# A change to a kernel

A Trainium2 kernel in raw Bass. Each change is traced through the code before it is run; then its result is given, and at the end why.

## The inputs

From the reference program:

~~~python
D_MODEL = 2048
BATCH = 1
SEQ = 512
DEPTH = 1
CHUNK = 64
SB_BLOCK = 128
N_MEM = 256
D_MIX = D_MODEL
N_GROUPS = 4
GROUP_WIDTH = D_MIX // N_GROUPS
N_GROUP_HEADS = 4
HEAD_DIM = GROUP_WIDTH // N_GROUP_HEADS
GLA_DK = HEAD_DIM // 2
GLA_LOWRANK = 16
GLA_NORMALIZER = 16.0
DN_CONV = 4
ROPE_THETA = 10000.0
N_CROSS_HEADS = 4
CROSS_HEAD_DIM = D_MODEL // N_CROSS_HEADS
D_FF = 4 * D_MODEL
NORM_EPS = 1e-6
RET_COLS = (GROUP_WIDTH, GROUP_WIDTH, GROUP_WIDTH, GROUP_WIDTH)
GLA_COLS = (N_GROUP_HEADS * GLA_DK, N_GROUP_HEADS * GLA_DK, GROUP_WIDTH, GROUP_WIDTH, GLA_LOWRANK)
SB_COLS = (GROUP_WIDTH, GROUP_WIDTH, GROUP_WIDTH)
DN_COLS = (3 * GROUP_WIDTH, GROUP_WIDTH, N_GROUP_HEADS, N_GROUP_HEADS)
IN_SPLITS = RET_COLS + GLA_COLS + SB_COLS + DN_COLS
D_IN = sum(IN_SPLITS)
kernel_name = "hybrid_parallel_group_streaming_encoder"
_drawn_inputs = setup_inputs
def setup_inputs(seed: int = 0) -> dict:
    key = jax.random.key(seed)
    ks = jax.random.split(key, 21)
    f32 = jnp.float32
    nrm = lambda k, shape, scale: jax.random.normal(k, shape, f32) * scale
    gain = lambda k, shape: 1.0 + 0.02 * jax.random.normal(k, shape, f32)
    offset = jax.random.randint(ks[2], (BATCH, 1), 0, 4096, dtype=jnp.int32)
    positions = offset + jnp.arange(SEQ, dtype=jnp.int32)[None, :]
    dt0 = jnp.exp(jax.random.uniform(ks[9], (DEPTH, N_GROUP_HEADS), f32,
                                     minval=math.log(1e-3), maxval=math.log(1e-1)))
    return {
        "x": jax.random.normal(ks[0], (BATCH, SEQ, D_MODEL), f32),
        "mem": jax.random.normal(ks[1], (BATCH, N_MEM, D_MODEL), f32),
        "positions": positions,
        "ln_mix": gain(ks[3], (DEPTH, D_MODEL)),
        "w_in": nrm(ks[4], (DEPTH, D_MODEL, D_IN), D_MODEL ** -0.5),
        "gla_w_up": nrm(ks[5], (DEPTH, GLA_LOWRANK, N_GROUP_HEADS * GLA_DK), GLA_LOWRANK ** -0.5),
        "gla_b_up": nrm(ks[6], (DEPTH, N_GROUP_HEADS * GLA_DK), 0.02),
        "dn_conv_w": nrm(ks[7], (DEPTH, DN_CONV, 3 * GROUP_WIDTH), DN_CONV ** -0.5),
        "dn_a_log": jnp.log(jax.random.uniform(ks[8], (DEPTH, N_GROUP_HEADS), f32, minval=1.0, maxval=16.0)),
        "dn_dt_bias": dt0 + jnp.log(-jnp.expm1(-dt0)),
        "mix_head_norm": gain(ks[10], (DEPTH, D_MIX)),
        "w_mix_out": nrm(ks[11], (DEPTH, D_MIX, D_MODEL), D_MIX ** -0.5),
        "ln_cross": gain(ks[12], (DEPTH, D_MODEL)),
        "ln_mem": gain(ks[13], (DEPTH, D_MODEL)),
        "w_cross_q": nrm(ks[14], (DEPTH, D_MODEL, D_MODEL), D_MODEL ** -0.5),
        "w_cross_kv": nrm(ks[15], (DEPTH, D_MODEL, 2 * D_MODEL), D_MODEL ** -0.5),
        "w_cross_o": nrm(ks[16], (DEPTH, D_MODEL, D_MODEL), D_MODEL ** -0.5),
        "ln_mlp": gain(ks[17], (DEPTH, D_MODEL)),
        "w_mlp_up": nrm(ks[18], (DEPTH, D_MODEL, D_FF), D_MODEL ** -0.5),
        "w_mlp_down": nrm(ks[19], (DEPTH, D_FF, D_MODEL), D_FF ** -0.5),
        "ln_final": gain(ks[20], (D_MODEL,)),
    }
def setup_inputs(seed=0):
    import zlib
    import numpy as np
    out = dict(_drawn_inputs(seed))
    spreads = {}
    factors = {'ln_mix': 2.877,
     'gla_b_up': 8.0,
     'mix_head_norm': 4.556,
     'ln_cross': 8.0,
     'ln_mem': 8.0,
     'ln_mlp': 10.645,
     'ln_final': 8.301}
    for name, (base, spread) in spreads.items():
        noise = np.random.default_rng([zlib.crc32(name.encode()), seed]).standard_normal(out[name].shape)
        drawn = base * np.exp(spread * noise) if base else spread * noise
        out[name] = __import__('jax').numpy.asarray(drawn.astype(out[name].dtype))
    for name, factor in factors.items():
        out[name] = (out[name] * factor).astype(out[name].dtype)
    return out
~~~

## The kernel

This version passes the check below. Parts that the changes do not touch are left out, as marked.

~~~python
import math
from contextlib import ExitStack
import concourse.bass as bass
from concourse import mybir
F32 = mybir.dt.float32
F32R = mybir.dt.float32r
I32 = mybir.dt.int32
ALU = mybir.AluOpType
ACT = mybir.ActivationFunctionType
AX = mybir.AxisListType
P = 128
EPS = 1e-6
HOP, SEG = "hop", "segment"
# ... lines 14 to 20 left out
    def at(self, d=0):
# ... lines 22 to 33 left out
class Chain:
    def __init__(self, eng, sem):
        self.eng, self.sem, self.count = eng, sem, Count()
    def put(self, ins):
        ins.then_inc(self.sem, 1)
        self.count.step()
    def sync(self):
        self.eng.wait_ge(self.sem, self.count.at())
    def link(self, ins):
        self.put(ins)
        self.sync()
# ... lines 45 to 50 left out
special_in vec_in small_in pos_in slab_hi slab_lo slab_mul slab_out consts heads_done x_in2 x_in3
# ... lines 52 to 54 left out
dn_inv dn_qk dn_dd dn_dt dn_masked dn_at dn_pair dn_tok dn_x dn_zero dn_ct dn_u dn_uev dn_v dn_uw dn_uwev dn_eg
# ... lines 56 to 62 left out
def build(nc, x_cols, mem_cols, positions, w_in, gla_w_up, dn_a_log, dn_dt_bias,
          w_mix_out, w_cross_q, w_cross_kv, w_cross_o, w_small, vec_cols, conv_cols,
          w_mlp_up, w_mlp_down, ln_final, inv_freq, out, park="Internal"):
    D, S = x_cols.shape
    NMEM = mem_cols.shape[1]
    KT, NT, MT = D // P, S // P, NMEM // P
# ... lines 69 to 97 left out
    C_BUP = CONV * 3 * NH
    C_N = C_BUP + 2
    KV0 = 1 + 4 * NH + 4 * NH + 6 * NH // 2 + 6 * NH // 2
# ... lines 101 to 106 stand in the diff
    w_cqt_v, w_co_v = (w[0].rearrange("(h d p) n -> p h d n", d=NH, p=P) for w in (w_cross_q, w_cross_o))
    w_dn_v = w_mlp_down[0].rearrange("(c j e p) n -> e p c j n", j=HM, e=2, p=P)
    def dram(name, shape):
# ... lines 110 to 115 left out
    with ExitStack() as ctx:
        def alloc(scope):
            return lambda name, shape, dt=F32: scope.enter_context(nc.sbuf_tensor(name, shape, dt))
        on = {name: ctx.enter_context(nc.semaphore(name)) for name in SEMS}
# ... lines 120 to 130 left out
        M = [ctx.enter_context(nc.psum_tensor(f"mix_ps{j}", [P, S], F32)) for j in range(6)]
# ... lines 132 to 140 left out
        sb = alloc(ctx)
# ... lines 142 to 145 left out
        with ExitStack() as scope:
            sb = alloc(scope)
            stage = sb("stage", [P, 2, 6, S])
            rows = sb("rows", [P, S])
# ... lines 150 to 159 left out
        sb = alloc(ctx)
# ... lines 161 to 164 left out
        sb = alloc(ctx)
# ... lines 166 to 178 left out
        sb = alloc(ctx)
# ... lines 180 to 182 left out
        ident = sb("ident", [P, P])
# ... lines 184 to 192 left out
        sb = alloc(mix)
        tri_round = sb("tri_round", [P, P], F32R)
        tri_incl = sb("tri_incl", [P, P])
# ... lines 196 to 201 stand in the diff
            sb("mixers_below", [P, 20 * S])
            oacc = sb("oacc", [P, S])
        sb = alloc(mix)
# ... lines 205 to 221 left out
        with ExitStack() as scope:
# ... lines 223 to 229 left out
            dn_lt = sb("dn_lt", [P, S])
            dn_at = sb("dn_at", [P, S])
            dn_ctt = sb("dn_ctt", [P, 2, S])
            dn_xx = sb("dn_xx", [P, S])
            dn_xt = sb("dn_xt", [P, S])
# ... lines 235 to 245 stand in the diff
            b_all = sb("b_all", [P, 2, S])
            gla_t = sb("gla_t", [P, 2, S])
            restart = sb("restart", [P, S])
# ... lines 249 to 281 left out
        sb = alloc(ctx)
# ... lines 283 to 314 left out
        FINAL_ORDER = [(2, 0), (3, 0), (2, 1), (3, 1), (0, 0), (1, 0), (0, 1), (1, 1)]
        SUM_AT = {T1: 0, T2: 2, T3: 4, T4: 6}
        def halves_of(t, n, which):
# ... lines 318 to 325 stand in the diff
        def score_ps(j):
            bank, at = SC[j]
# ... lines 328 to 330 left out
        def _(sp):
# ... lines 332 to 471 left out
        def _(pool):
            chain = Chain(pool, on["pool_chain"])
            pool.dma_start(convs[:], conv_cols).then_inc(on["vec_in"], 16)
            chain.put(nc.gpsimd.memset(ident[:], 0.0))
            chain.put(nc.gpsimd.memset(ones[:], 1.0))
            chain.put(nc.gpsimd.memset(eps_col[:], EPS))
            chain.sync()
            nc.gpsimd.affine_select(out=ident[:], in_=ident[:], compare_op=ALU.not_equal, fill=1.0, base=0,
                                    pattern=[[-1, P]], channel_multiplier=1).then_inc(on["consts"], 1)
# ... lines 481 to 488 left out
            def triangle(t, sign, base, op):
                chain.link(nc.gpsimd.memset(t.bitcast(F32), 1.0))
                chain.put(nc.gpsimd.affine_select(out=t, in_=t.bitcast(F32), compare_op=op, fill=0.0, base=base,
                                                  pattern=[[-sign, P]], channel_multiplier=sign))
            triangle(tri_round[:], 1, 0, ALU.is_ge)
            chain.put(nc.gpsimd.memset(ones_round[:].bitcast(F32), 1.0))
            triangle(tri_incl[:], -1, 0, ALU.is_ge)
            triangle(tri_strict[:], -1, 0, ALU.is_gt)
            for n, h in enumerate(LEVELS):
                nb = P // (2 * h)
                chain.link(nc.gpsimd.memset(lvl_mask[:, n], 0.0))
                upper = lvl_mask[:, n].rearrange("p (b two h) -> p b two h", two=2, h=h)[:, :, 1, :]
                chain.link(nc.gpsimd.memset(upper, 1.0))
                chain.link(nc.gpsimd.affine_select(out=upper, in_=upper, compare_op=ALU.is_ge, fill=0.0, base=0,
                                                   pattern=[[-2 * h, nb], [0, h]], channel_multiplier=1))
                chain.put(nc.gpsimd.affine_select(out=upper, in_=upper, compare_op=ALU.is_ge, fill=0.0, base=h - 1,
                                                  pattern=[[2 * h, nb], [0, h]], channel_multiplier=-1))
            chain.sync()
            nc.gpsimd.memset(cols[0:1, 31:32], 0.0).then_inc(on["consts"], 1)
            pool.dma_start(pos_row[:], positions).then_inc(on["pos_in"], 16)
            pool.dma_start(freq_col[:], inv_freq).then_inc(on["pos_in"], 16)
# ... lines 510 to 515 stand in the diff
                slot = heads.first % 2
                pool.dma_start(y_park[bass.ds(tile, 1), :, :].rearrange("a p s -> p a s"),
                               ytile[:, slot:slot + 1, :]).then_inc(y_parked[slot], 16)
# ... lines 519 to 531 left out
            with pool.Fori(0, NH // 2) as i:
                slabs.enter(i, 8)
                heads.enter(i, 2)
# ... lines 535 to 553 stand in the diff
            slabs.leave(NH // 2)
            heads.leave(NH // 2)
            for par in range(2):
# ... lines 557 to 607 left out
            def sum_squares(park=False, squared=xsq):
                for k in range(KT):
# ... lines 610 to 615 left out
                    else:
                        pool.wait_ge(on["xacc_ready"], squares.at())
                        ins = nc.gpsimd.tensor_tensor(xacc[:], xacc[:], squared[:, k % 2], ALU.add)
# ... lines 619 to 630 left out
            def sum_hidden(p, buf):
# ... lines 632 to 636 left out
                nc.gpsimd.tensor_tensor(s4, a12, s2, ALU.subtract).then_inc(on["u_summed"], 1)
# ... lines 638 to 662 left out
            pool.dma_start(b12[:].rearrange("p j n -> p (j n)"),
                           ln_final.rearrange("(a d) -> a d", a=1).broadcast_to([P, D])).then_inc(on["vec_in"], 16)
# ... lines 665 to 673 left out
        def _(pe):
            slabs, act, act_out, heads, levels = Count(), Count(), Count(), Count(), Count()
            mm = nc.tensor.matmul
# ... lines 677 to 708 left out
            def turn(dst, src, done, n=NT):
                for t in range(n):
                    last = nc.tensor.transpose(dst[:, t * P:(t + 1) * P], src(t), ident[:])
# ... lines 712 to 714 left out
            def norm_sum():
                pe.wait_ge(on["sq_ready"], heads.at(1))
                mm(M[1][:], ones[:], sq[:], start=True, stop=True).then_inc(on["norm_sum"], 1)
            def scores(k, q, done):
                for j in range(NT):
                    last = mm(score_ps(j), k[:, j * P:(j + 1) * P], q[:, j * P:S], start=True, stop=True)
                last.then_inc(on[done], 1)
            def attend(weights):
                pe.wait_ge(on["vtok_ready"], heads.at(1))
                for j in range(NT):
                    last = mm(M[0][:, j * P:S], vtok[:, j], packed(weights, j), start=j == 0, stop=j == NT - 1)
                last.then_inc(on["o_ready"], 1)
            pe.wait_ge(on["consts"], 1)
            def opening_total():
                for _ in range(11):
                    yield HOP
                pe.wait_ge(on["o_add"], KT)
                mm(M[0][:], ones[:], oacc[:], start=True, stop=True).then_inc(on["opening_pe"], 1)
                yield SEG
            def tables():
                pe.wait_ge(on["opening_dve"], 1)
                pe.wait_ge(on["opening_act"], 1)
                mm(M[0][:], ones[0:1, :], pos_rowf[:], start=True, stop=True).then_inc(on["opening_pe"], 1)
# ... lines 738 to 740 left out
                for n, r in enumerate((BETA, DECAY)):
                    for t in range(NT):
                        last = nc.tensor.transpose(M[1 + n][:, t * NH:(t + 1) * NH], rows[r:r + NH, t * P:(t + 1) * P],
                                                   ident[r:r + NH, r:r + NH])
# ... lines 745 to 764 left out
            def delta_norms(hd):
                for n, t in enumerate((dn_gb, dn_dt)):
                    pe.wait_ge(on["dn_sq"], hd * 2 + (n + 1))
                    mm(M[n][:], ones[:], t[:], start=True, stop=True).then_inc(on["dn_l2"], 1)
# ... lines 769 to 774 left out
            def delta(par, hd):
# ... lines 776 to 780 left out
                for n, half in enumerate((slice(P // 2, P), slice(0, P // 2))):
                    last = mm(M[n][:], ones_round[half, :], dn_rows[half, :], start=True, stop=True)
# ... lines 783 to 787 left out
                for c in range(NT):
                    mm(tile(M[2], c), tile(k, c), tile(k, c), start=True, stop=True)
                    last = mm(tile(M[3], c), tile(k, c), tile(q, c), start=True, stop=True)
# ... lines 791 to 800 stand in the diff
                                  halves_of(tile(dn_xx, c), n, 0), start=True, stop=True)
                    last.then_inc(on["dn_u"], 1)
                    yield HOP
                    yield HOP
                    pe.wait_ge(on["dn_uev"], hd * 6 + n)
                    for c in range(NT):
                        if n == 5:
                            mm(halves_of(tile(M[3], c), n, 0), tile(dn_xt, c), halves_of(tile(dn_uu, c), n, 0), start=True,
                               stop=True)
                        rows = slice(0, P if n < 6 else P // 2)
# ... lines 811 to 819 stand in the diff
                    else:
                        yield HOP
                        yield HOP
                pe.wait_ge(on["dn_x"], hd * 7 + 7)
                pe.wait_ge(on["dn_bvk"], hd + 1)
                for c in range(NT):
                    mm(tile(M[2], c), tile(dn_xt, c), tile(dn_bv, c), start=True, stop=True)
                    last = mm(tile(M[3], c), tile(dn_kbe, c), tile(dn_xt, c), start=True, stop=True)
# ... lines 828 to 831 left out
                pe.wait_ge(on["dn_masked"], hd + 1)
                pe.wait_ge(on["dn_inv"], hd * 2 + 4)
                for c in range(NT):
                    if c:
                        pe.wait_ge(on["dn_state"], hd * 3 + c)
                        mm(M[4][:, 0:P], tile(dn_wt, c), dn_st[:], start=True, stop=True).then_inc(on["dn_ws"], 1)
                        mm(tile(M[0], c), dn_st[:], tile(dn_qg, c), start=True, stop=False)
                        yield HOP
                        pe.wait_ge(on["dn_vnew"], hd * 3 + c)
                    v_new = dn_vn[:] if c else tile(dn_uu, 0)
                    if c < NT - 1:
                        mm(M[5][:, 0:P], tile(dn_kdec, c), v_new, start=True, stop=True).then_inc(on["dn_ds"], 1)
                    last = mm(tile(M[0], c), v_new, tile(dn_at, c), start=c == 0, stop=True)
# ... lines 845 to 855 left out
            def gla_logits():
                pe.wait_ge(on["up_in"], 16)
                for p in range(2):
                    mm(M[p][:], gla_up[:, p * P:(p + 1) * P], rows[0:RANK, :], start=True, stop=True).then_inc(
                        on["gla_z"], 1)
            def gla(par):
# ... lines 862 to 869 left out
                for c in range(NT):
                    for hh in range(2):
                        last = mm(cut(M[2 + hh], c, c + 1), cut(half(k, hh), c, c + 1),
# ... lines 873 to 879 left out
                for n in range(9):
                    for _ in range((7 - 3 * par, 2)[n] if n < 2 else 3 if n % 2 else 5):
# ... lines 882 to 884 left out
                    ps = [M[4 + hh] if n % 2 == 0 else M[2 + hh] for hh in range(2)]
                    if n == 1:
                        pe.wait_ge(on["gla_lvout"], par * 8 + 1)
                    elif n in (2, 3):
                        pe.wait_ge(on["gla_topout"], par * 2 + n - 1)
                    elif n >= 4:
                        pe.wait_ge(on["gla_lvout"], par * 8 + n - 2)
                    for c in range(2 if n < 2 else NT):
                        for hh in range(2):
                            if n == 0:
                                last = mm(cut(ps[hh], 2 * c, 2 * c + 2), cut(half(qk, hh), c, c + 1),
                                          cut(half(qk, hh), 2, 4), start=True, stop=True)
                            elif n == 1:
                                last = mm(cut(ps[hh], c, c + 1), cut(half(qk, hh), 2 * c, 2 * c + 1),
# ... lines 899 to 929 left out
            def stick(par):
                for hh in range(2):
# ... lines 932 to 934 left out
                    if hd == 2:
                        pe.wait_ge(on["mem_add"], KT)
                        mm(M[1][:, 0:NMEM], ones[:], macc[:], start=True, stop=True).then_inc(on["mem_total"], 1)
# ... lines 938 to 1011 left out
            def total(n):
# ... lines 1013 to 1015 left out
                mm(M[5][:], ones[:], xacc[:], start=True, stop=True).then_inc(on["x_total"], 1)
# ... lines 1017 to 1174 left out
        def _(act):
# ... lines 1176 to 1178 left out
            RET_LINKS, DN_LINKS = 6, 13
            def split_hi():
# ... lines 1181 to 1185 left out
                fn(w_hi[:, slot], w_raw[:, slot], ACT.Copy).then_inc(on["slab_hi"], 1)
# ... lines 1187 to 1199 left out
            def values(bank):
                act.wait_ge(on["vt_ready"], heads.at(1))
                fn(vtok[:].rearrange("p t s -> p (t s)"), bank[:], ACT.Copy).then_inc(on["vtok_ready"], 1)
# ... lines 1203 to 1217 left out
            fn(small(w_hi), small(w_raw), ACT.Copy).then_inc(on["slab_hi"], 1)
            for q in range(4):
                act.wait_ge(x_in[q], 16)
                for k in range(4 * q, 4 * q + 4):
                    fn(act_hi[:, k], x_t[:, k], ACT.Copy, scale=vecs[:, V_MIX + k:V_MIX + k + 1]).then_inc(on["xg_hi"], 1)
                if q < 3:
                    square_x(q)
            def opening():
# ... lines 1226 to 1228 left out
                act.wait_ge(on["consts"], 1)
# ... lines 1230 to 1232 left out
            def tables():
                b, a = slice(BETA, BETA + NH), slice(DECAY, DECAY + NH)
# ... lines 1235 to 1237 left out
                chain.put(fn(sq[b], rows[b], ACT.Exp, scale=-1.0))
                chain.put(fn(cols[a, 22:23], cols[a, 20:21], ACT.Exp))
                chain.link(fn(gtmp[a], rows[a], ACT.Identity, bias=cols[a, 21:22]))
# ... lines 1241 to 1246 left out
                for h in range(NH):
                    last = fn(ret_dec[:, h], dist[:], ACT.Exp, scale=LOG_GAMMA[h])
                    if h < NH - 1:
                        chain.put(last)
# ... lines 1251 to 1253 left out
                chain.put(fn(sin_t[:], sin_t[:], ACT.Sin))
# ... lines 1255 to 1259 left out
                for n in range(2):
                    last = fn(rcols[:, :, n * NH:(n + 1) * NH], M[1 + n][:, 0:NT * NH].rearrange("p (t h) -> p t h", h=NH),
                              ACT.Copy)
                last.then_inc(on["opening_act"], 1)
                yield SEG
            def retention(par):
                head_starts()
                act.wait_ge(on["slab_out"], slabs.at(-1))
                for n in range(2):
                    chain.put(fn(ret_t[0:CH, n], stage[CH:P, par, n], ACT.Copy, scale=-1.0))
                    last = fn(ret_t[CH:P, n], stage[0:CH, par, n], ACT.Copy)
                    if n == 0:
                        chain.put(last)
# ... lines 1273 to 1300 left out
            def delta(hd):
                act.wait_ge(on["bcast_ps"], hd + 1)
                act.wait_ge(on["dn_qk"], hd + 1)
                fn(dn_gb[:], M[0][:], ACT.Copy).then_inc(on["dn_gbev"], 1)
# ... lines 1305 to 1307 left out
                chain.link(fn(dn_cols[:, 0:3].rearrange("p a t -> p (a t)"),
                              dn_cols[:, 4:7].rearrange("p a t -> p (a t)"), ACT.Exp))
                nc.scalar.copy(cols[:, 18:19], cols[:, 17:18]).then_inc(on["dn_colexp"], 1)
# ... lines 1311 to 1319 stand in the diff
                take_u(3)
                delta_silu(hd + 1, 0, dn_temp[0])
                take_u(4)
# ... lines 1323 to 1329 left out
                chain.put(fn(dn_uu[:], M[2][:], ACT.Copy))
                chain.sync()
                fn(dn_wt[:], M[3][:], ACT.Copy).then_inc(on["dn_uwev"], 1)
# ... lines 1333 to 1344 left out
            def gla(par):
# ... lines 1346 to 1354 left out
                for n in range(9):
# ... lines 1356 to 1359 left out
                    if n < 2:
                        act.wait_ge(on["gla_lv"], par * 9 + n + 1)
                        for hh in range(2):
                            bank, o = M[4 - 2 * n + hh], gla_o[:, hh]
                            if n == 0:
                                last = fn(o[:, P:5 * P], bank[:], ACT.Copy)
                            else:
                                chain.put(fn(o[:, 0:P], bank[:, 0:P], ACT.Copy))
                                last = fn(o[:, 5 * P:6 * P], bank[:, P:2 * P], ACT.Copy)
                            if hh == 0:
                                chain.put(last)
# ... lines 1371 to 1381 left out
            def stick(par):
                for hh in range(2):
# ... lines 1384 to 1391 left out
                    for at, n, bank in parts:
                        last = fn(sb_x[:, at:at + n], bank[:, 0:n], ACT.Copy, scale=QSCALE)
                        if at < OFF[2]:
                            chain.put(last)
# ... lines 1396 to 1404 left out
                    fn(sb_hi[:], sb_m[:], ACT.Copy).then_inc(on["sb_hi"], 1)
# ... lines 1406 to 1466 left out
            for k in range(KT):
                wait_free(k)
                fn(act_hi[:, k, 0:NMEM], mem_back[:, k], ACT.Copy, scale=vecs[:, V_MEM + k:V_MEM + k + 1]).then_inc(
# ... lines 1470 to 1478 left out
            def activations(gain=None, free=wait_free):
                for k in range(KT):
# ... lines 1481 to 1483 left out
                    fn(act_hi[:, k], main[:, k], ACT.Copy, **scale).then_inc(on["xg_hi"], 1)
# ... lines 1485 to 1491 left out
            def key_hi(p):
                act.wait_ge(kv_loaded[p], 16)
                fn(k_hi[p][:], k_raw[p][:], ACT.Copy).then_inc(on["key_hi"], 1)
# ... lines 1495 to 1508 left out
            def scores_hi(j, hh):
# ... lines 1510 to 1512 left out
                fn(product_part(vo_hi, j, hh), quads(down_ps[3 * (1 - slabs.first % 2)][:]), ACT.Copy).then_inc(
# ... lines 1514 to 1542 left out
            def value_hi(k):
                free_scored(k)
                fn(act_hi[:, k, 0:NMEM], v_raw[:, k], ACT.Copy).then_inc(on["xg_hi"], 1)
            def values_hi(h):
                slabs.step()
                act.wait_ge(on["slab_mul"], slabs.at())
                fn(vo_hi[:, MT * h:MT * (h + 1)], down_ps[3 * (1 - slabs.first % 2)][:], ACT.Copy).then_inc(on["vo_hi"], 1)
                split_hi()
            def turned_hi(i, src):
                fn(pt_part(act_hi, i), halves(src), ACT.Copy).then_inc(on["pt_hi"], 1)
# ... lines 1553 to 1588 left out
            def hidden_hi(c, j):
# ... lines 1590 to 1592 left out
                fn(u_hi[:], ucomb[:, j % 2, 1:], ACT.Copy).then_inc(on["u_hi_done"], 1)
            def up_chunk(c, first=False, last=False):
                for w in range(MC):
# ... lines 1596 to 1600 left out
                    if first and 2 <= w <= NT + 1:
                        for g in (0, 2):
                            act.wait_ge(on["main_turned"], 4 * (w - 2) + g + 1)
                            fn(main[:, 4 * g:4 * g + 4, (w - 2) * P:(w - 1) * P],
                               M[2 + g][:].rearrange("p (k d) -> p k d", d=P), ACT.Copy).then_inc(on["main_even"], 1)
# ... lines 1606 to 1615 left out
            def half_hi(c, h):
# ... lines 1617 to 1620 left out
                elif q == B11:
# ... lines 1622 to 1625 left out
                fn(half_w[0][h % 4][:], source[q][:, 2 * half:2 * half + 2], ACT.Copy).then_inc(on["slab_hi"], 1)
# ... lines 1627 to 1650 left out
            def final_rstd(a, done):
                act.wait_ge(on["fin_squared"], squares.n)
                for t in (a, a + 1):
                    chain.put(fn(fcols[:, 4, t:t + 1], fcols[:, 2, t:t + 1], ACT.Ln, scale=1.0 / D,
# ... lines 1655 to 1686 left out
        @block.vector
        def _(dve):
            chain = Chain(dve, on["dve_chain"])
# ... lines 1690 to 1696 stand in the diff
                dve.wait_ge(on["slab_hi"], slabs.at(2))
                tt(w_lo[:, slot], w_raw[:, slot], f32(w_hi[:, slot]), ALU.subtract).then_inc(on["slab_lo"], 1)
            def evict_scaled(dst):
# ... lines 1700 to 1734 left out
            tt(small(w_lo), small(w_raw), f32(small(w_hi)), ALU.subtract).then_inc(on["slab_lo"], 1)
            dve.wait_ge(on["special_in"], 32)
            for k in range(KT):
                dve.wait_ge(on["xg_hi"], k + 1)
                stt(out=act_lo[:, k], in0=x_t[:, k], scalar=vecs[:, V_MIX + k:V_MIX + k + 1], in1=f32(act_hi[:, k]),
                    op0=ALU.mult, op1=ALU.subtract).then_inc(on["act_ready"], 1)
# ... lines 1741 to 1750 left out
            def tables():
                b, a = slice(BETA, BETA + NH), slice(DECAY, DECAY + NH)
                yield HOP
                chain.link(ts(rows[b], rows[b], -80.0, None, ALU.max))
# ... lines 1755 to 1769 left out
                chain.put(v.reciprocal(rows[b], sq[b]))
                chain.put(v.memset(nrm[a], 1.0))
                chain.sync()
                chain.put(v.memset(nrm[a, 0::P], 0.0))
                chain.link(stt(out=gtmp[a], in0=gtmp[a], scalar=0.0, in1=sq[a], op0=ALU.max, op1=ALU.add))
                chain.link(ts(gtmp[a], gtmp[a], cols[a, 22:23], -1.0, ALU.mult, ALU.mult))
                v.tensor_tensor_scan(rows[a], nrm[a], gtmp[a], 0.0, ALU.mult, ALU.add).then_inc(on["opening_dve"], 1)
# ... lines 1777 to 1785 left out
            def retention(par, hd):
# ... lines 1787 to 1790 left out
                for n, t in enumerate((q, k)):
                    dst = (ret_q, ret_k)[n]
                    chain.put(tt(dst[:], t, cos_t[:], ALU.mult))
                    chain.link(tt(ret_t[:, n], ret_t[:, n], sin_t[:], ALU.mult))
                chain.put(tt(ret_q[:], ret_q[:], ret_t[:, 0], ALU.add))
# ... lines 1796 to 1829 left out
            def delta_rows(hd):
                of_head = lambda r: ident[r:r + NH, bass.ds(hd + r, 1)]
                for r in (DECAY, BETA):
                    chain.put(ts(dn_rows[r:r + NH], rows[r:r + NH], of_head(r), None, ALU.mult))
                chain.sync()
                for r, rest in ((DECAY, 3 * P // 4), (BETA, 0)):
                    last = stt(out=dn_rows[rest:rest + NH], in0=rows[r:r + NH], scalar=of_head(r),
                               in1=f32(dn_rows[r:r + NH]), op0=ALU.mult, op1=ALU.subtract)
# ... lines 1838 to 1843 stand in the diff
                    delta_conv(0, 0, t)
                delta_silu(0, (0, 1))
                yield SEG
# ... lines 1847 to 1851 left out
            def delta(par, hd):
                gcol = rcols[:, :, bass.ds(hd + NH, 1)]
                beta = rcols[:, :, bass.ds(hd, 1)]
                col = lambda n: dn_cols[:, n].unsqueeze(2)
                wide = lambda c: c.broadcast_to([P, NT, P])
# ... lines 1857 to 1859 left out
                chain.put(tt(flat3(dn_bs[:]), flat3(M[1][:]), every_tile(tri_strict[:]), ALU.mult))
                dve.wait_ge(on["dn_gbev"], hd + 1)
                chain.link(tt(flat3(dn_dt[:]), flat3(dn_gb[:]), wide(gcol), ALU.subtract))
                ts(dn_dt[:], dn_dt[:], 0.0, None, ALU.min).then_inc(on["dn_dd"], 1)
                g_last = dn_gb[:, P - 1::P].unsqueeze(2)
                v.tensor_copy(col(4), gcol)
                tt(col(5), g_last, gcol, ALU.subtract)
                v.tensor_copy(col(6), g_last).then_inc(on["dn_cols"], 1)
                dve.wait_ge(on["vt_ready"], heads.at(1))
                tt(flat3(dn_bv[:]), flat3(M[4][:]), wide(beta), ALU.mult).then_inc(on["vtok_ready"], 1)
# ... lines 1870 to 1872 left out
                tt(dn_lt[:], M[2][:], dn_bs[:], ALU.mult).then_inc(on["dn_pair"], 1)
                tt(dn_at[:], M[3][:], dn_dt[:], ALU.mult).then_inc(on["dn_at"], 1)
                dve.wait_ge(on["dn_colexp"], hd + 1)
                chain.link(tt(col(7), col(0), beta, ALU.mult))
# ... lines 1877 to 1887 stand in the diff
                    if n == 5:
                        xx = halves_of(dn_xx[:], n, 0)
# ... lines 1890 to 1911 stand in the diff
                delta_conv(1 - par, hd + 1, 2)
                take_v(6)
# ... lines 1914 to 1916 left out
                for c in range(NT):
                    if c:
                        dve.wait_ge(on["dn_ws"], hd * 3 + c)
                        tt(dn_vn[:], dn_uu[:, c * P:(c + 1) * P], M[4][:, 0:P], ALU.subtract).then_inc(on["dn_vnew"], 1)
# ... lines 1921 to 1934 left out
            def gla_logits():
                chain.link(v.memset(restart[:], 1.0))
                chain.put(v.memset(restart[:, 0::CH], 0.0))
                for p in range(2):
                    dve.wait_ge(on["gla_l"], p + 1)
                    chain.link(stt(out=gla_t[:, p], in0=gla_t[:, p], scalar=0.0, in1=gla_e[:, p], op0=ALU.min,
                                   op1=ALU.subtract))
                    chain.put(v.tensor_tensor_scan(b_loc[:, p], restart[:], gla_t[:, p], 0.0, ALU.mult, ALU.add))
                    chain.put(v.tensor_tensor_scan(b_all[:, p], gla_t[:, p], restart[:], 0.0, ALU.add, ALU.min))
                chain.sync()
            def gla(par):
# ... lines 1946 to 1949 left out
                def distances(n):
# ... lines 1951 to 1953 left out
                    mid = lo[:, :, h - 1:h].broadcast_to([P, S // (2 * h), h])
                    chain.put(tt(e_up, up, mid, ALU.subtract))
                    tt(e_lo, mid, lo, ALU.subtract).then_inc(on["gla_d"], 1)
                def decayed(n):
# ... lines 1958 to 1963 left out
                    chain.put(tt(d_up, halves(gla_qs[:], h)[1], e_up, ALU.mult))
                    tt(d_lo, halves(k, h)[0], e_lo, ALU.mult).then_inc(on["gla_qe"], 1)
                    dve.wait_ge(on["gla_qe"], par * 9 + n + 1)
                def take(n):
                    dve.wait_ge(on["gla_lv"], par * 9 + n + 1)
                    mask = every_tile(lvl_mask[:, n - 2].bitcast(mybir.dt.uint32))
                    for hh in range(2):
                        bank = M[4 + hh] if n % 2 == 0 else M[2 + hh]
                        ins = v.copy_predicated(flat3(gla_s[:, hh]), mask, flat3(bank[:]))
                        if hh == 0:
                            chain.put(ins)
# ... lines 1975 to 1982 left out
                for n in range(9):
                    if n != 1:
                        decayed(n)
                    if n == 0:
                        decayed(1)
                        dve.wait_ge(on["gla_diag"], par + 1)
                        for hh in range(2):
                            ins = tt(flat3(gla_s[:, hh]), flat3(M[2 + hh][:]), every_tile(ident[:]), ALU.mult)
# ... lines 1991 to 2012 left out
            def stick(par):
                for hh in range(2):
# ... lines 2015 to 2025 left out
                    tt(sb_m[:], sb_m[:], sb_l[:], ALU.subtract).then_inc(on["sb_keep"], 1)
                    dve.wait_ge(on["sb_hi"], hd + 1)
                    tt(sb_lo[:], sb_m[:], f32(sb_hi[:]), ALU.subtract).then_inc(on["sb_lk"], 1)
# ... lines 2029 to 2041 left out
            tt(rows[0:SMALL], G[0][0:SMALL], rstd[0:SMALL], ALU.mult).then_inc(on["slab_out"], 1)
# ... lines 2043 to 2094 left out
            for k in range(KT):
                dve.wait_ge(on["mem_hi"], k + 1)
                stt(out=act_lo[:, k, 0:NMEM], in0=mem_back[:, k], scalar=vecs[:, V_MEM + k:V_MEM + k + 1],
                    in1=f32(act_hi[:, k, 0:NMEM]), op0=ALU.mult, op1=ALU.subtract).then_inc(
# ... lines 2099 to 2160 left out
            def key_lo(p):
                dve.wait_ge(on["key_hi"], p + 1)
                tt(k_lo[:], k_raw[p][:], f32(k_hi[p][:]), ALU.subtract).then_inc(on["key_lo"], 1)
            def scores_lo(n, j, hh):
# ... lines 2165 to 2167 left out
                tt(product_part(vo_lo, j, hh), quads(down_ps[3 * (1 - slabs.first % 2)][:]),
                   f32(product_part(vo_hi, j, hh)), ALU.subtract).then_inc(on["slab_out"], 1)
            def head_max(p, n):
# ... lines 2171 to 2175 left out
                stt(out=ccols[:, 1, both], in0=ccols[:, 0, both], scalar=-1.0,
                    in1=crs[:, 1, both].unsqueeze(2).broadcast_to([P, 2, 2]), op0=ALU.mult, op1=ALU.mult).then_inc(
# ... lines 2178 to 2208 left out
            def value_lo(k):
                splits.step()
                dve.wait_ge(on["xg_hi"], KT + splits.n)
                tt(act_lo[:, k, 0:NMEM], v_raw[:, k], f32(act_hi[:, k, 0:NMEM]), ALU.subtract).then_inc(on["act_ready"], 1)
            def values_lo(n):
# ... lines 2214 to 2218 left out
                tt(vo_lo[:, pair], down_ps[3 * (1 - slabs.first % 2)][:], f32(vo_hi[:, pair]), ALU.subtract).then_inc(
                    on["slab_out"], 1)
                split_lo()
            def turned_lo(i, src):
                dve.wait_ge(on["pt_hi"], i + 1)
                tt(pt_part(act_lo, i), halves(src), f32(pt_part(act_hi, i)), ALU.subtract).then_inc(on["pt_ready"], 1)
# ... lines 2225 to 2253 left out
            def hidden_lo(c, j):
# ... lines 2255 to 2257 left out
                tt(u_lo[:], ucomb[:, j % 2, 1:], f32(u_hi[:]), ALU.subtract).then_inc(on["u_lo_done"], 1)
# ... lines 2259 to 2285 left out
            def half_lo(c, h):
                q, half = h % 14 // 2, h % 2
                dve.wait_ge(on["slab_hi"], c * 28 + (SLABS + h + 1))
                tt(half_w[1][h % 4][:], source[q][:, 2 * half:2 * half + 2], f32(half_w[0][h % 4][:]),
                   ALU.subtract).then_inc(on["slab_lo"], 1)
            def first_sum(c, n, half):
# ... lines 2292 to 2297 left out
                tt(t1[:, cut], b12[:, cut], b11[:, cut], ALU.subtract).then_inc(on["half_sums"], 1)
            def second_sum(c, n, half):
# ... lines 2300 to 2303 left out
                tt(t24[:, cut], b22[:, cut], t1[:, cut], ALU.subtract).then_inc(on["half_sums"], 1)
            def third_sum(c, n, half):
                cut = slice(2 * half, 2 * half + 2)
                dve.wait_ge(on["slab_lo"], c * 28 + (14 * n + SLABS - 14 + 11 + half))
                tt(t3[:, cut], b22[:, cut], b12[:, cut], ALU.subtract).then_inc(on["half_sums"], 1)
            def fourth_sum(c, n, half):
# ... lines 2310 to 2313 left out
                tt(t24[:, cut], b21[:, cut], t24[:, cut], ALU.subtract).then_inc(on["half_sums"], 1)
# ... lines 2315 to 2431 left out
~~~

## The check

Each version is built for the chip and then run in the instruction-level simulator with its race detector on. The run must end, and the outputs must be finite and agree with the reference within bounds. A version can fail by a data race, a semaphore race, a deadlock, NaN or inf, wrong values, a read of memory that it has not written, or a refusal by the build. The simulator fills memory that was never written with NaN and refuses most reads of bytes that still belong to an earlier tile. The race detector takes semaphore waits and drains, with what follows from them, as order. Queue order serves between TensorE's matmuls and transposes, except in the row-tile case below; on another engine it does not order a compute instruction's write after an earlier compute instruction's read, whatever the distance. It also counts as data races, when nothing orders them, two engines on one PSUM bank and 32-partition quadrant, reads included; two matmuls from different row tiles of one tiling mode into one bank and quadrant; and two Pool instructions in which different Q7 cores both read or both write the same 16 partitions, the cores being counted from each operand's start partition. A wait on an engine's compute instruction covers its earlier compute instructions. Most reads of SBUF or PSUM bytes last written under another tensor's name are refused, padding included.

## Change 1, to the kernel above

~~~diff
--- before.py
+++ after.py
@@ -101,6 +101,7 @@
     OUT0 = KV0 + 2 * KT
     KV_SIDE = 12
     BETA, DECAY = 32, 64
+    BK, NB = 32, P // 32
     SMALL = DECAY + NH
     kview = lambda w: w[0].rearrange("(k p) n -> p k n", p=P)
     w_in_v, w_out_v, w_ckv_v, w_up_v = map(kview, (w_in, w_mix_out, w_cross_kv, w_mlp_up))
@@ -196,6 +197,9 @@
         tri_strict = sb("tri_strict", [P, P])
         ones_round = sb("ones_round", [P, P], F32R)
         lvl_mask = sb("lvl_mask", [P, 7, P])
+        blk_mask = sb("blk_mask", [P, 5, BK])
+        blk_ident = sb("blk_ident", [P, BK])
+        blk_u = sb("blk_u", [P, 4, NT, BK])
         with ExitStack() as scope:
             sb = alloc(scope)
             osq = sb("osq", [P, 4, S])
@@ -235,11 +239,15 @@
             dn_uu = sb("dn_uu", [P, S])
             dn_bv = sb("dn_bv", [P, S])
             dn_kdec = sb("dn_kdec", [P, S])
+            blk_l = sb("blk_l", [P, NT, BK])
+            blk_x = sb("blk_x", [P, NT, BK])
+            blk_xt = sb("blk_xt", [P, NT, BK])
             dn_st = sb("dn_st", [P, P])
             dn_vn = sb("dn_vn", [P, P])
             dn_cols = sb("dn_cols", [P, 8, NT])
         dn_temp = (dn_gb, dn_dt, dn_bs)
         dn_kbe, dn_wt, dn_qg = dn_s[:, 0], dn_s[:, 1], dn_s[:, 2]
+        blk_c = dn_wt.rearrange("p (n c s) -> p n c s", n=4, s=BK)
         with ExitStack() as scope:
             sb = alloc(scope)
             b_loc = sb("b_loc", [P, 2, S])
@@ -318,8 +326,13 @@
             return t.rearrange("p (b two h) -> p b two h", two=2, h=2 ** n)[:, :, which, :]
         past_first = lambda c, inside: not isinstance(c, int) or c > 0 or inside
         flat3 = lambda t: t.rearrange("p (t s) -> p t s", s=P)
+        flat = lambda t: t[:].rearrange("p c s -> p (c s)")
         per_tile = lambda c: c.unsqueeze(2).broadcast_to([P, NT, P])
         every_tile = lambda m: m.unsqueeze(1).broadcast_to([P, NT, P])
+        def block_rows(g):
+            return slice(g * BK, (g + 1) * BK)
+        def diagonal(t, g):
+            return flat3(t[block_rows(g)])[:, :, block_rows(g)]
         def packed(t, j):
             return t[:, OFF[j]:OFF[j] + WID[j]]
         SC = [(3, 0), (4, 0), (5, 0), (5, WID[2])]
@@ -510,6 +523,13 @@
             chain.link(nc.gpsimd.iota(dist[:], pattern=[[1, S]], base=0, channel_multiplier=-1,
                                       allow_small_or_imprecise_dtypes=True))
             nc.gpsimd.memset(pos_rowf[:], 0.0).then_inc(on["dist_ready"], 1)
+            for g in range(NB):
+                r = block_rows(g)
+                for n in range(5):
+                    chain.put(nc.gpsimd.tensor_copy(blk_mask[r, n], lvl_mask[r, 6 - n, r]))
+                chain.put(nc.gpsimd.tensor_copy(blk_ident[r], ident[r, r]))
+            chain.sync()
+            nc.gpsimd.memset(blk_u[:], 0.0).then_inc(on["consts"], 1)
             slabs, heads = Count(5), Count()
             def park_y(tile):
                 pool.wait_ge(on["heads_done"], heads.at(2))
@@ -535,19 +555,14 @@
                 for par in range(2):
                     hd = i * 2 + par
                     pool.wait_ge(on["dn_pair"], hd + 1)
-                    for n in range(7):
-                        if n == 2:
-                            pool.wait_ge(on["dn_at"], hd + 1)
-                            nc.gpsimd.tensor_tensor(flat3(dn_at[:]), flat3(dn_at[:]), every_tile(tri_incl[:]),
-                                                    ALU.mult).then_inc(on["dn_masked"], 1)
-                            pool.wait_ge(on["dn_x"], hd * 7 + 1)
-                        if n >= 3:
-                            pool.wait_ge(on["dn_v"], hd * 6 + (n - 2))
-                        lvl = lvl_mask[:, 6 - n]
-                        nc.gpsimd.tensor_tensor(flat3(dn_ctt[:, n % 2]), flat3(dn_lt[:]), every_tile(lvl),
+                    for n in (5, 6):
+                        nc.gpsimd.tensor_tensor(flat3(dn_ctt[:, n % 2]), flat3(dn_lt[:]), every_tile(lvl_mask[:, 6 - n]),
                                                 ALU.mult).then_inc(on["dn_ct"], 1)
-                        if n == 0 or n >= 3:
-                            nc.gpsimd.memset(dn_uu[:], 0.0).then_inc(on["dn_zero"], 1)
+                    for t in (dn_xt, dn_xx, dn_uu):
+                        nc.gpsimd.memset(t[:], 0.0).then_inc(on["dn_zero"], 1)
+                    pool.wait_ge(on["dn_at"], hd + 1)
+                    nc.gpsimd.tensor_tensor(flat3(dn_at[:]), flat3(dn_at[:]), every_tile(tri_incl[:]),
+                                            ALU.mult).then_inc(on["dn_masked"], 1)
                     make_gate(stage[:, par, 3])
                     park_y(i * 2 + (Y_DN + par))
                     slabs.step(4)
@@ -791,10 +806,33 @@
                 last.then_inc(on["dn_gram"], 1)
                 yield HOP
                 turn(M[5], lambda t: tile(k, t), "dn_tok")
-                for _ in range(7):
+                for _ in range(6):
                     yield HOP
-                for n in range(1, 7):
-                    pe.wait_ge(on["dn_ct"], hd * 7 + (n + 1))
+                for n in range(1, 5):
+                    pe.wait_ge(on["dn_x"], hd * 7 + n)
+                    yield HOP
+                    for c in range(NT):
+                        for g in range(NB):
+                            r = block_rows(g)
+                            last = mm(halves_of(M[2][r, c * BK:(c + 1) * BK], n, 0), blk_c[r, n - 1, c],
+                                      halves_of(blk_x[r, c], n, 0), start=True, stop=True)
+                    last.then_inc(on["dn_u"], 1)
+                    yield HOP
+                    pe.wait_ge(on["dn_uev"], hd * 6 + n)
+                    yield HOP
+                    for c in range(NT):
+                        for g in range(NB):
+                            r = block_rows(g)
+                            last = mm(halves_of(M[4][r, c * BK:(c + 1) * BK], n, 1), blk_u[r, n - 1, c],
+                                      halves_of(blk_xt[r, c], n, 1), start=True, stop=True)
+                    last.then_inc(on["dn_v"], 1)
+                    if n in (1, 4):
+                        yield SEG
+                    else:
+                        for _ in range(4 - n):
+                            yield HOP
+                for n in range(5, 7):
+                    pe.wait_ge(on["dn_ct"], hd * 2 + (n - 4))
                     pe.wait_ge(on["dn_x"], hd * 7 + n)
                     for c in range(NT):
                         last = mm(halves_of(tile(M[2], c), n, 0), tile(dn_ctt[:, n % 2], c),
@@ -811,9 +849,7 @@
                         last = mm(halves_of(tile(M[4], c), n, 1)[rows], tile(dn_uu, c)[:, rows],
                                   halves_of(tile(dn_xt, c), n, 1), start=True, stop=True)
                     last.then_inc(on["dn_v"], 1)
-                    if n in (1, 4):
-                        yield SEG
-                    elif n == 5:
+                    if n == 5:
                         yield HOP
                         delta_norms(hd + 1)
                         yield HOP
@@ -1311,9 +1347,11 @@
                 fn(dn_gb[:], dn_gb[:], ACT.Exp).then_inc(on["dn_eg"], 1)
                 def take_u(n):
                     act.wait_ge(on["dn_u"], hd * 6 + n)
-                    if n < 6:
-                        act.wait_ge(on["dn_zero"], hd * 5 + n)
-                    fn(halves_of(dn_uu[:], n, 0), halves_of(M[2][:], n, 0), ACT.Copy).then_inc(on["dn_uev"], 1)
+                    if n == 5:
+                        act.wait_ge(on["dn_zero"], hd * 3 + 3)
+                    u = blk_u[:, n - 1].rearrange("p c s -> p (c s)") if n < 5 else dn_uu[:]
+                    ps = M[2][:, 0:NT * BK] if n < 5 else M[2][:]
+                    fn(halves_of(u, n, 0), halves_of(ps, n, 0), ACT.Copy).then_inc(on["dn_uev"], 1)
                 take_u(1)
                 yield SEG
                 take_u(2)
@@ -1690,7 +1728,7 @@
             slabs, heads, parked = Count(), Count(), Count()
             v = nc.vector
             tt, ts, stt = v.tensor_tensor, v.tensor_scalar, v.scalar_tensor_tensor
-            RET_LINKS, DN_LINKS = 6, 25
+            RET_LINKS, DN_LINKS = 6, 36
             f32 = lambda t: t.bitcast(F32)
             def split_lo():
                 slot = (slabs.first + 1) % 2
@@ -1838,6 +1876,7 @@
                 last.then_inc(on["bcast_rows"], 1)
             def delta_first():
                 yield HOP
+                dve.wait_ge(on["consts"], 3)
                 chain.link(v.memset(dn_rows[:].bitcast(F32), 0.0))
                 delta_rows(0)
                 for t in range(2):
@@ -1877,11 +1916,34 @@
                 dve.wait_ge(on["dn_tok"], hd + 1)
                 tt(flat3(dn_kbe), flat3(M[5][:]), wide(col(7)), ALU.mult)
                 tt(flat3(dn_kdec[:]), flat3(M[5][:]), wide(col(1)), ALU.mult).then_inc(on["dn_bvk"], 1)
-                dve.wait_ge(on["dn_ct"], hd * 7 + 1)
-                chain.link(tt(flat3(dn_xt[:]), every_tile(ident[:]), flat3(dn_ctt[:, 0]), ALU.subtract))
-                v.transpose(dn_xx[:], dn_xt[:]).then_inc(on["dn_x"], 1)
+                for g in range(NB):
+                    chain.put(v.tensor_copy(blk_l[block_rows(g)], diagonal(dn_lt, g)))
+                chain.sync()
+                over = lambda m: m.unsqueeze(1).broadcast_to([P, NT, BK])
+                chain.link(tt(blk_x[:], blk_l[:], over(blk_mask[:, 0]), ALU.mult))
+                chain.link(tt(blk_xt[:], over(blk_ident[:]), blk_x[:], ALU.subtract))
+                for n in range(4):
+                    tt(blk_c[:, n], blk_l[:], over(blk_mask[:, n + 1]), ALU.mult)
+                v.transpose(flat(blk_x), flat(blk_xt)).then_inc(on["dn_x"], 1)
                 dve.wait_ge(on["dn_eg"], hd + 1)
                 tt(dn_qg, dn_c[:, 0], dn_gb[:], ALU.mult).then_inc(on["dn_qg"], 1)
+                def take_block_v(n):
+                    dve.wait_ge(on["dn_x"], hd * 7 + n)
+                    dve.wait_ge(on["dn_v"], hd * 6 + n)
+                    xt = halves_of(flat(blk_xt), n, 1)
+                    chain.link(tt(xt, xt, halves_of(M[4][:, 0:NT * BK], n, 1), ALU.subtract))
+                    if n < 4:
+                        v.transpose(flat(blk_x), flat(blk_xt)).then_inc(on["dn_x"], 1)
+                        return
+                    dve.wait_ge(on["dn_zero"], hd * 3 + 2)
+                    for g in range(NB - 1):
+                        chain.put(v.transpose(diagonal(dn_xx, g), blk_xt[block_rows(g)]))
+                    for g in range(NB):
+                        last = v.tensor_copy(diagonal(dn_xt, g), blk_xt[block_rows(g)])
+                        if g < NB - 1:
+                            chain.put(last)
+                    chain.sync()
+                    last.then_inc(on["dn_x"], 1)
                 def take_v(n):
                     dve.wait_ge(on["dn_x"], hd * 7 + n)
                     dve.wait_ge(on["dn_v"], hd * 6 + n)
@@ -1890,22 +1952,18 @@
                         chain.put(tt(xx, xx, halves_of(M[3][:], n, 0), ALU.subtract))
                     rows = slice(0, P if n < 6 else P // 2)
                     xt = halves_of(dn_xt[:], n, 1)[rows]
-                    last = tt(xt, xt, halves_of(M[4][:], n, 1)[rows], ALU.subtract)
-                    if n < 5:
-                        chain.link(last)
-                        last = v.transpose(dn_xx[:], dn_xt[:])
-                    last.then_inc(on["dn_x"], 1)
-                yield SEG
-                take_v(1)
+                    tt(xt, xt, halves_of(M[4][:], n, 1)[rows], ALU.subtract).then_inc(on["dn_x"], 1)
+                yield SEG
+                take_block_v(1)
                 yield HOP
                 delta_rows(hd + 1)
                 dve.wait_ge(on["dn_at"], hd + 1)
                 dve.wait_ge(on["dn_qg"], hd + 1)
                 for t in range(2):
-                    take_v(t + 2)
+                    take_block_v(t + 2)
                     delta_conv(1 - par, hd + 1, t)
                 yield SEG
-                take_v(4)
+                take_block_v(4)
                 delta_silu(hd + 1, (0, 1))
                 yield HOP
                 take_v(5)
~~~

### Trace

1. Hunks in order.
- H1: `BK, NB = 32, 4`.
- H2, H3: new SBUF `blk_mask` [P,5,32], `blk_ident`, `blk_u` [P,4,4,32] (scope `mix`); `blk_l`, `blk_x`, `blk_xt` [P,4,32]; `blk_c` is a view of `dn_wt` = `dn_s[:, 1]`.
- H4: helpers `flat`, `block_rows`, `diagonal`.
- H5: Pool fills `blk_mask` and `blk_ident`, zeroes `blk_u`, adds a third `consts` increment.
- H6: Pool per head: 2 `dn_ct`, 3 `dn_zero`, 1 `dn_masked`; waits on `dn_x` and `dn_v` removed.
- H7, H8: PE levels 1–4 become 32×32 matmuls into M[2] and M[4]; levels 5, 6 wait on `dn_ct` at hd*2+(n-4).
- H9: ACT `take_u` writes `blk_u` for n<5.
- H10, H11: DVE `DN_LINKS` 25→36; wait `consts` ≥3.
- H12, H13: DVE builds the block operands; `take_block_v` serves n=1..4.

2. Semaphore counts per head. `dn_ct`: 2 increments; PE waits hd*2+1 (n=5) and hd*2+2 (n=6). `dn_zero`: 3 in the order xt, xx, uu; DVE waits hd*3+2, ACT hd*3+3. `dn_u`, `dn_v`, `dn_uev`: 4+2 = 6. `dn_x`: the first transpose, `take_block_v` 1..4, `take_v` 5 and 6 give 7, matching `hd * 7 + 7`. For hd=3 the last waits are `dn_ct` 8, `dn_zero` 12, `dn_x` 28, all reachable by count.

3. `DN_LINKS`. Removed links: 1 (`ident - dn_ctt`) plus 4 (`chain.link(last)` for n=1..4) = 5. Added: 4 copies, 2 links, 4 links in `take_block_v`, 3 transposes, 3 copies = 16. 25−5+16 = 36, equal to the new constant.

4. Do the block matmuls conflict in PSUM? For level n=1, c=0: g=0 reads SBUF partitions 0–31 and writes M[2] partitions 0–31; g=1 uses 32–63 on both sides; g=3 uses 96–127. The Trainium skill, "TensorE: Matmul & The Clock Gate", takes the row tile from the operands' start partition and the column tile from the output's, at 0/32/64/96. The four row tiles share bank M[2], but each writes its own quadrant. Matmuls into one quadrant (c=0..3, same g) come from one row tile. The check counts bank and quadrant together, so these pairs are apart. Every matmul has `start=True, stop=True`, so nothing accumulates. The move to full-array matmuls at n=5 sits behind `dn_x` ≥ hd*7+5, which follows `dn_v` ≥ hd*6+4.

5. M[2] and M[4] against their readers. PE's level-1 write of M[2] waits `dn_x` hd*7+1, a DVE increment later than `tt(dn_lt[:], M[2][:], ...)`. Level n+1 writes M[2] after PE waited `dn_uev` hd*6+n. Level n+1 writes M[4] after `dn_x` hd*7+n+1, which follows the linked read of M[4]. All three are ordered.

6. `blk_c` aliases `dn_wt`. Four unlinked `tt` write it; the transpose's `dn_x` increment covers them for PE. The previous head's PE read `mm(M[4][:, 0:P], tile(dn_wt, c), ...)` signals `dn_ws`, on which DVE waits up to hd*3+3 before the next head. ACT's later `fn(dn_wt[:], M[3][:])` comes after `take_u` of level 6, hence after all block reads. The tensor name stays `dn_s`.

7. Is `blk_u` right in its unwritten halves? Each level owns slot n−1; ACT writes only `which=0` halves, and the other halves keep the zeros of the single memset. DVE waits `consts` ≥3 in `delta_first`; ACT and PE inherit that through `dn_x` and `dn_u`. The rewrite for the next head follows DVE's `dn_v` wait through the same chain. Existing waits `consts` ≥1 are met first by the `ident` select, and all increments come from Pool. With `osq` and `mixers_below` shifted up by 640+128+2048 = 2816 bytes per partition, `blk_u` lies outside that overlay. The second group adds 1536 bytes. The space total cannot be formed from the printed lines.

8. The Pool copies in H5. `tensor_copy(blk_mask[r, n], lvl_mask[r, 6 - n, r])` runs 5 times per g, plus one `blk_ident` copy, with `chain.put` only and no wait until all 24 are issued. The check counts Q7 cores from each operand's start partition. For g=0, cores 0 and 1 take partitions 0–15 and 16–31; for g=1 the same cores take 32–47 and 48–63; for g=3, 96–111 and 112–127. Copies within one g use the same core for the same partitions, and different g touch disjoint partitions, so the 24 do not conflict among themselves. Against full-width instructions: the `lvl_mask` writes end in `chain.sync()`, `iota` is linked, and the sync after the copies precedes `memset(blk_u)`. One full-width instruction remains: `nc.gpsimd.memset(pos_rowf[:], 0.0).then_inc(on["dist_ready"], 1)` directly before the copies, with no Pool wait. `pos_rowf` is the moving operand beside `ones[0:1, :]`, so it has one partition, 0. Core 0 writes it, and core 0 writes partitions 0–15 at g=0; g≥1 starts at 32. No two cores meet on one group of 16 partitions.

9. Removed Pool waits: `dn_x` hd*7+1 and `dn_v` hd*6+1..4. Pool now zeroes `dn_xt`, `dn_xx`, `dn_uu` after `dn_pair` hd+1 only. That increment is a DVE instruction after all of the previous head's DVE work. The previous PE readers: `dn_xt` at the `dn_bv`/`dn_kbe` matmuls, before `dn_ws`; `dn_xx` at level 6, before `dn_v`; `dn_uu` tile 0 at c=0, before the c=1 `dn_ws`. DVE waited on each. `dn_ctt` was last read at level 6, covered likewise. The three memsets and two products are full-width, so each core keeps its own partitions.

10. `dn_uu` at levels 5 and 6. One memset leaves zeros before ACT writes the h=32 halves at n=5. At n=6 columns 0:64 are rewritten and only `[:, rows]` = 0:64 is read. Old code also had 5 zeroings with none for level 6.

11. End of `take_block_v(4)`. The loop issues 3 transposes into `dn_xx` and 4 copies into `dn_xt`; then `chain.sync()` issues a wait, and `last.then_inc(on["dn_x"], 1)` attaches to the g=3 copy, issued before the wait. A wait on that increment covers the earlier DVE instructions, so PE at `dn_x` hd*7+5 is ordered. Whether the builder accepts an increment attached after a later wait was emitted, the Trainium skill does not say.

12. The missing block g=3 of `dn_xx`. It stays zero. At n=5 PE reads `halves_of(tile(dn_xx, c), 5, 0)`: columns 0:32 and 64:96. At n=6 it reads columns 0:64. Columns 96:128 are never read, so three transposes suffice.

13. DVE transposes. The Trainium skill, "VectorE: DVE Perf Modes", says DVE transposes independent 32×32 blocks. `flat(blk_xt)` is [128,128], each block being one diagonal block (g, c), as needed. `diagonal(dn_xx, g)` is [32,4,32] against `blk_xt[rows]` [32,4,32]; shapes agree, and both start at partition 32g. The next transpose overwrites `blk_x` after `dn_v` hd*6+n, which follows PE's read of it. `blk_l` is rewritten a head later, behind linked instructions.

14. HOP and SEG counts. SEG still falls after levels 1 and 4. HOPs move: PE waits `dn_x` then yields, which changes interleaving only. The driver that consumes HOP is left out, so a wait cycle with the interleaved streams cannot be traced.

15. Weighing. No printed line shows a fault: counts match, aliasing is ordered, and the values reproduce the old levels block by block. The riskiest new access is the four row tiles writing one bank, closed by `r = block_rows(g)` on both the operands and `M[2][r, ...]`, one quadrant each. Open items rest on unseen lines (SBUF room, HOP interleaving) or on what the builder accepts (the late `then_inc`, operand legality at partition 96). The forecast is a pass.

Verdict before the run: it passes the check (chance of passing: 62 in 100).

### Result

The version passed the check. It also gave the right result on a Trainium2 chip.

## Why change 1 passed

A near version failed with a data race:

~~~text
RaceCondition: Serialization hazard (Pool instruction with Q7 core 0 writing SBUF partitions 32-47 then Pool instruction with Q7 core 2 writing SBUF partitions 32-47): the earlier instruction is Pool instruction #62 and engine Pool is only synchronized with Pool instructions through #50 when the current instruction issues; two Q7 cores both reading, or both writing, the same 16 SBUF partitions at the same time can corrupt data and hang the Pool engine (seen on trn2 hardware). Make the Pool engine wait for the earlier instruction's completion before it issues the current one.
Earlier instruction:
[cut]
~~~

From that version to this one:

~~~diff
--- before.py
+++ after.py
@@ -518,10 +518,4 @@
                                                   pattern=[[2 * h, nb], [0, h]], channel_multiplier=-1))
             chain.sync()
-            for g in range(NB):
-                for n in range(5):
-                    chain.put(nc.gpsimd.tensor_copy(blk_mask[block_rows(g), n], lvl_mask[block_rows(g), 6 - n, block_rows(g)]))
-                chain.put(nc.gpsimd.tensor_copy(blk_ident[block_rows(g)], ident[block_rows(g), block_rows(g)]))
-            chain.put(nc.gpsimd.memset(blk_u[:], 0.0))
-            chain.sync()
             nc.gpsimd.memset(cols[0:1, 31:32], 0.0).then_inc(on["consts"], 1)
             pool.dma_start(pos_row[:], positions).then_inc(on["pos_in"], 16)
@@ -530,4 +524,11 @@
                                       allow_small_or_imprecise_dtypes=True))
             nc.gpsimd.memset(pos_rowf[:], 0.0).then_inc(on["dist_ready"], 1)
+            for g in range(NB):
+                r = block_rows(g)
+                for n in range(5):
+                    chain.put(nc.gpsimd.tensor_copy(blk_mask[r, n], lvl_mask[r, 6 - n, r]))
+                chain.put(nc.gpsimd.tensor_copy(blk_ident[r], ident[r, r]))
+            chain.sync()
+            nc.gpsimd.memset(blk_u[:], 0.0).then_inc(on["consts"], 1)
             slabs, heads = Count(5), Count()
             def park_y(tile):
@@ -1876,4 +1877,5 @@
             def delta_first():
                 yield HOP
+                dve.wait_ge(on["consts"], 3)
                 chain.link(v.memset(dn_rows[:].bitcast(F32), 0.0))
                 delta_rows(0)
~~~

The weakest place was the new Pool set-up. The rule comes from the check and the message: two Pool instructions may not have different Q7 cores both reading, or both writing, the same 16 partitions unless a Pool wait or an explicit drain orders them. Cores are counted from each operand's start partition, and the tensors need not be the same.

The copies into `blk_mask[r, n]` and `blk_ident[r]` at g=1 start at partition 32, so core 0 writes 32–47. The full-width `memset(blk_u[:], 0.0)` writes 32–47 with core 2.

The near version issued `chain.put(nc.gpsimd.memset(blk_u[:], 0.0))` straight after the 24 copies and placed `chain.sync()` only after it. The message names cores and partitions, not tensors. With six copies per g after #50, #62 is likely the g=1 `blk_ident` copy, and the current instruction is the memset, the only full-width Pool write between the copies and the next `chain.sync()`. This version puts `chain.sync()` between the copies and the memset. The memset carries its own `consts` increment, on which DVE waits ≥3.

The check counts from the start partition, and the message says that such a pair can corrupt data and hang the Pool engine. No chip run of the near version is shown.

The 32×32 matmuls share M[2] and M[4], but `r = block_rows(g)` keeps each row tile in its own quadrant.

The trace in hindsight. Step 8 decided it: "the sync after the copies precedes `memset(blk_u)`", with core 0 on partitions 32–47 at g=1, as in the message. One phrase there is false: "One full-width instruction remains". `pos_rowf` has one partition, as the step itself then infers from `ones[0:1, :]`; its declaration is left out. The counts hold: 25−5+16 = 36, 24 copies, 2816 and 1536 bytes, last waits 8, 12 and 28.

Steps 7 (space), 11 (late `then_inc`) and 14 (HOP driver) rested on left-out lines or builder behaviour. The result settles them, and the operands at partition 96: the kernel built, ended, and was right on the chip.

To carry over. When a change adds Pool instructions on partition slices that start at 32, 64 or 96, count the Q7 cores from each operand's start partition. Check that a Pool wait or an explicit drain stands between those instructions and any neighbouring full-width Pool write, or read where both read, even one of another tensor.
